# A change to a kernel

A Trainium2 kernel in raw Bass. Each change is traced through the code before it is run; then its result is given, and at the end why.

## The inputs

From the reference program:

~~~python
D_MODEL = 1024
BATCH = 1
SEQ = 512
DEPTH = 1
CONV_CH = D_MODEL
CONV_K = 31
HEAD_DIM = 128
N_HEADS = D_MODEL // HEAD_DIM
DELTA_W = N_HEADS * HEAD_DIM
SHORT_CONV = 5
N_DIR = 2
CHUNK = 64
D_FF = -(-8 * D_MODEL // (3 * 256)) * 256
PLE_DIM = 256
NORM_EPS = 1e-6
LN_EPS = 1e-5
IN_SIZES = (CONV_CH, CONV_CH, DELTA_W, DELTA_W, DELTA_W, DELTA_W,
            N_DIR * N_HEADS, N_DIR * N_HEADS, D_MODEL, D_MODEL)
IN_TOTAL = sum(IN_SIZES)
POOL_WINDOWS = (2, 4, 8, 16)
POOL_WIDTH = D_MODEL // 2
POOL_GROUP = POOL_WIDTH // len(POOL_WINDOWS)
HEAD_DIM_2 = 64
N_HEADS_2 = (D_MODEL // 2) // HEAD_DIM_2
N_KV_HEADS = 2
ATTN_WIDTH = N_HEADS_2 * HEAD_DIM_2
KV_WIDTH = N_KV_HEADS * HEAD_DIM_2
WINDOW = 128
BLOCK = 128
ROPE_THETA = 500000.0
ROT_DIM = HEAD_DIM_2 // 4
MIX_WIDTH = POOL_WIDTH + ATTN_WIDTH
IN_WIDTH = POOL_WIDTH + ATTN_WIDTH + 2 * KV_WIDTH
D_FF_2 = 2816
EPS = 1e-6
NEG_INF = -1e30
_drawn_inputs = setup_inputs
def setup_inputs(seed=0):
    out = dict(first_inputs(seed))
    for name, value in second_inputs(seed + 1).items():
        if name != "x":
            out[name + "_2"] = value
    return out
def setup_inputs(seed=0):
    import zlib
    import numpy as np
    out = dict(_drawn_inputs(seed))
    spreads = {}
    factors = {'conv_dw_b': 5.456,
     'conv_ln_b': 8.0,
     'delta_norm_g': 3.019,
     'g_pl': 5.85,
     'sinks_2': 5.755,
     'ffn2_post_2': 3.535}
    for name, (base, spread) in spreads.items():
        noise = np.random.default_rng([zlib.crc32(name.encode()), seed]).standard_normal(out[name].shape)
        drawn = base * np.exp(spread * noise) if base else spread * noise
        out[name] = __import__('jax').numpy.asarray(drawn.astype(out[name].dtype))
    for name, factor in factors.items():
        out[name] = (out[name] * factor).astype(out[name].dtype)
    return out
~~~

## The kernel

This version passes the check below. Parts that the changes do not touch are left out, as marked.

~~~python
import numpy as np
import concourse.bass as bass
from concourse import mybir
from contextlib import ExitStack
F32 = mybir.dt.float32
F32R = mybir.dt.float32r
ALU = mybir.AluOpType
ACT = mybir.ActivationFunctionType
P = 128
T = 512
D = 1024
KT = D // P
FT = 2816 // P
KH = FT // 2
H = 8
HH = 4
NC = T // P
# ... lines 18 to 37 left out
def constant_table():
# ... lines 39 to 45 left out
    for lv in range(LEVELS):
        s = 1 << lv
        same = row // (2 * s) == col // (2 * s)
        low = same & (row // s % 2 == 1) & (col // s % 2 == 0)
        up = same & (row // s % 2 == 0) & (col // s % 2 == 1)
        at = C_LVL + lv * 2 * W64
# ... lines 52 to 68 left out
        self.src, self.cols, self.at = [], [], {}
    def add(self, name, src, cols):
        self.at[name] = len(self.src)
        self.src.append(src)
        self.cols.append(cols)
class Outs:
    def __init__(self):
        self.reader, self.at = [], {}
    def add(self, name, reader):
        self.at[name] = len(self.reader)
        self.reader.append(reader)
    def count(self, o):
        return self.reader[:o + 1].count(self.reader[o])
def build(nc, a, out):
    ctx = ExitStack()
    with ctx:
        sems = {}
        def S(name):
            if name not in sems:
                sems[name] = ctx.enter_context(nc.semaphore(name))
            return sems[name]
# ... lines 90 to 92 left out
        def at(name, cols, dtype=F32, offset=None, shape=None):
# ... lines 94 to 103 left out
        a_hi = at("a_hi", KT * T, F32R, shape=[P, KT, T])
        a_lo = at("a_lo", KT * T, F32R, shape=[P, KT, T])
        X_OFF = base[0]
# ... lines 107 to 110 left out
        gate_p = at("gate_p", 59)
        eps_t = gate_p[:, 33:37]
        tmp1 = at("tmp1", T)
        tmp2 = at("tmp2", T)
        sq = at("sq", 2 * T, shape=[P, 2, T])
        acc = at("acc", T)
        rstd = at("rstd", T)
        nst = at("nst", 16, shape=[P, 2, 8])
        ost = at("ost", 8 * NC, shape=[P, 8 * NC])
        R_OFF = base[0]
        ident = consts[:, C_ID:C_ID + P]
        ones = consts[:, C_ONE:C_ONE + P]
        tri = [consts[:, C_TRI + d * P:C_TRI + (d + 1) * P] for d in range(2)]
        id64 = consts[:, C_I64:C_I64 + W64]
        def v(name, t):
            return vec[:, t, VEC.index(name):VEC.index(name) + 1]
# ... lines 127 to 134 left out
        oT = at("oT", KT * T, offset=X_OFF, shape=[P, KT, T])
        gat = at("gat", 6 * 64, shape=[P, 6, NC, 16])
        D_OFF = base[0]
        J = 2 * HH
# ... lines 139 to 193 left out
        pB = ctx.enter_context(nc.psum_tensor("pB", [P, J, P], F32))
        pC = ctx.enter_context(nc.psum_tensor("pC", [P, J, P], F32))
        c0 = pC[:, 0:HH, :].rearrange("p (j a) b -> p (j a b)", a=1).rearrange("p (j c) -> p j c", c=W64)
# ... lines 197 to 202 stand in the diff
        spill_z = nc.dram_tensor("spill_z", [H, P, T], F32, kind="Internal").ap()
        spill_p = nc.dram_tensor("spill_p", [KT, P, T], F32, kind="Internal").ap()
        U = Units()
# ... lines 206 to 239 left out
        for key in MIX:
# ... lines 241 to 245 left out
        O = Outs()
        AUX = {}
        def aux(key, reader):
            O.add(key, reader)
            AUX[key] = len(AUX)
        for t in range(KT):
            O.add(("pl", t), "A")
        for t in range(KT):
# ... lines 254 to 277 stand in the diff
            O.add(("wo", i), "D")
        def ffn_outs(f):
            for m in range(FT):
                O.add(("fg" + f, m), "D")
                O.add(("fu" + f, m), "D")
# ... lines 283 to 298 left out
        for i, key in enumerate(MFILL):
# ... lines 300 to 315 left out
        UNIT = 3 * KT
        assert sum(GAP) == 4 * UNIT and taps_unit * (KT - 2) + 4 * sum(TAP) >= len(TAPS)
        def cslot(t):
            return cacc[:, t, :] if t < 2 else cpad[:, t - 2, 0:T]
        def csum_in(t):
            return oT[:, KT - 1] if t == KT - 1 else cslot(t)
        def wait(eng, name, value):
            if not isinstance(value, int) or value > 0:
                eng.wait_ge(S(name), value)
        def ev_wait(eng, key):
            o = O.at[key]
            eng.wait_ge(S("ev" + O.reader[o]), O.count(o))
        def unit_out(eng, key, n=None):
            eng.wait_ge(S("gemm"), (U.at[key] if n is None else n) + 1)
        def aux_out(eng, key):
# ... lines 331 to 336 stand in the diff
        pb2 = pB[:, :, :].rearrange("p (b h k) c -> p b h k c", b=2, h=2)
# ... lines 338 to 352 left out
        tmps = (tmp1, tmp2)
        SETS = ["h", "conv", "o", "ffn0", "pg", "ffn1", "mix", "out", "ffn2"]
        def set_count(s, t):
            return SETS.index(s) * KT + t + 1
        block = ctx.enter_context(nc.Block())
        @block.sync
        def _(sp):
# ... lines 360 to 364 left out
            def side(t, src, ready):
                sp.wait_ge(S(ready[0]), ready[1])
                sp.dma_start(tmps[t % 2][:], src).then_inc(S(f"side{t % 2}"), 16)
            def ev(key):
                return ("ev" + O.reader[O.at[key]], O.count(O.at[key]))
            sp.dma_start(praw[:], a["p"]).then_inc(S("in_p"), 16)
            load(0)
            sp.dma_start(xin[:], a["x"]).then_inc(S("in_x"), 16)
            sp.dma_start(consts[:], a["consts"]).then_inc(S("in_c"), 16)
            sp.dma_start(vec[:], a["vec"]).then_inc(S("in_v"), 16)
            load(1)
            sp.dma_start(swt[:], a["swt"]).then_inc(S("in_s"), 16)
            sp.dma_start(gate_p[:], a["gate_p"]).then_inc(S("in_g"), 16)
            for n in range(2, U.at[("fg0", 0)] + 4):
# ... lines 379 to 388 stand in the diff
                            sp.wait_ge(S("o_acc"), 8)
                        else:
                            sp.wait_ge(S("yv"), t - 1)
                        sp.dma_start(gst[:, t % 2], spill_g[KT + t]).then_inc(S(f"sgb{t % 2}"), 16)
# ... lines 393 to 395 left out
                if n == U.at[("glb", 5)]:
                    sp.wait_ge(S("plf"), KT)
                    sp.dma_start(spill_p.rearrange("t p n -> p t n"), ptile[:]).then_inc(S("spp"), 16)
# ... lines 399 to 421 left out
        def _(pe):
            def begin(key):
                o = O.at[key]
                if o >= 2:
                    q = o - 2
                    pe.wait_ge(S("ev" + O.reader[q]), O.count(q))
                return pg[:, o % 2, :]
# ... lines 429 to 438 left out
            def fresh(s):
                return ("a_lo", set_count(s, 0))
# ... lines 441 to 444 left out
            def unit(key, act=None, part=None, ready=None):
                n = U.at[key]
                if part is None or part[0] == 0:
                    pe.wait_ge(S("w_lo"), n + 1)
                    begin(key)
                ins = products(n, act or act_a(), KT, bank(key), w_tile, part, ready=ready)
                if part is None or part[1] == UNIT:
                    ins.then_inc(S("gemm"), 1)
            def column_sums(key, src, lhs=ones):
                pe.matmul(begin(key), lhs, src, start=True, stop=True).then_inc(S("aux"), 1)
            def token_sums(dst, srcs):
                for c in range(NC):
                    for q, src in enumerate(srcs):
                        ins = pe.matmul(dst[:, c:c + 1], src[:, c * P:(c + 1) * P], ones[:, 0:1], start=q == 0,
                                        stop=q == len(srcs) - 1)
                return ins
            def spread(dst, factors):
                for c in range(NC):
                    ins = pe.matmul(dst[:, c * P:(c + 1) * P], factors[:, c:c + 1].to_broadcast([P, P]), ident,
                                    start=True, stop=True)
                return ins
# ... lines 466 to 495 left out
            for c in range(NC):
                tok = slice(c * P, (c + 1) * P)
                for k in range(KT):
                    for p_, (b, w) in enumerate(((a_hi, w_hi), (a_lo, w_hi), (a_hi, w_lo))):
                        ins = pe.matmul(dst[:, c * 32:(c + 1) * 32], b[:, k, tok],
# ... lines 501 to 512 stand in the diff
                    pe.wait_ge(S("s_upd"), NC - 1)
                for hh in range(HH + 1):
# ... lines 515 to 520 stand in the diff
                            ins = token_sums(nb[:, NC * i:NC * i + NC], (sq[:, i, :],))
                        ins.then_inc(S("l2s"), 1)
                    if hh < HH:
                        unit(("qkv", 3 * h + 1))
                    if hh:
                        pe.wait_ge(S("l2i"), h)
# ... lines 527 to 534 stand in the diff
                        for c in range(NC):
                            ins = pe.transpose(trb[:, 0, c * P:(c + 1) * P], kT[:, hh - 1, c * P:(c + 1) * P], ident)
                        ins.then_inc(S("trp"), 1)
                        pe.wait_ge(S("silu"), 3 * h)
                        for c in range(NC):
                            ins = pe.transpose(trb[:, 1, c * P:(c + 1) * P],
                                               sacc[:, (h - 1) % 2, 2, c * P:(c + 1) * P], ident)
# ... lines 542 to 548 stand in the diff
                    return pe.transpose(dst, src, id64[s, :])
# ... lines 550 to 558 left out
            def delta(R):
                half, r = divmod(R, NC)
                prob = [(j, j // HH, j % HH, chunk(j // HH, r)) for j in range(J)]
                wait(pe, "g_all", 1)
                wait(pe, "o_acc", R)
                if r == 0:
                    pe.wait_ge(S("trc"), 2 * HH * (half + 1))
                for j, d, hh, c in prob:
                    g_col = gat[:, 0, c, d * 8 + HH * half + hh:d * 8 + HH * half + hh + 1]
                    ins = pe.matmul(pA[:, j, :], g_col.to_broadcast([P, P]), tri[d], start=True, stop=True)
                ins.then_inc(S("grow"), 1)
                for j, d, hh, c in prob:
                    tok = slice(c * P, (c + 1) * P)
                    ins = pe.matmul(pB[:, j, :], kT[:, hh, tok], kT[:, hh, tok], start=True, stop=True)
# ... lines 573 to 643 left out
            qkv(0)
# ... lines 645 to 667 stand in the diff
            def ffn(f, nu, s):
                def step(i):
                    for j in range(4):
# ... lines 671 to 683 left out
                        products(U.at[(nm, j // 2)], act_a(), KT, dst, w_tile,
                                 (NORM_AT, UNIT) if first and j == 1 else None,
                                 ready=fresh(s) if first and j == 0 else None).then_inc(S("gemm"), 1)
# ... lines 687 to 790 left out
        def _(act):
# ... lines 792 to 810 left out
            def root(nu):
                act.wait_ge(S("nsum"), nu + 1)
                act.activation(nst[:, 0, 0:NC], nb[:, 0:NC], ACT.Sqrt, scale=1.0 / (P * NORMS[nu]),
                               bias=eps_t[:, 0:1]).then_inc(S("root"), 1)
            def high_o(h):
                act.wait_ge(S("on_z"), h + 1)
                act.activation(a_hi[:, h], oT[:, h], ACT.Copy).then_inc(S("a_hi"), 1)
# ... lines 818 to 847 left out
            act.activation(gat[:, 5, 0, :], gate_p[:, 0:16], ACT.Exp).then_inc(S("gA"), 1)
            act.wait_ge(S("gD"), 1)
            act.activation(gat[:, 2], gat[:, 3], ACT.Exp).then_inc(S("gA"), 1)
            act.wait_ge(S("gA"), 2)
# ... lines 852 to 867 stand in the diff
                    unit_out(act, key)
                    if h == 0 and i == 0:
                        act.wait_ge(S("a_lo"), KT)
                        act.wait_ge(S("spp"), 16)
                    wait(act, "stap", SK * (3 * (h - 1) + i + 1))
                    act.activation(pad[:, i, SP_:SP_ + T], bank(key), ACT.Copy).then_inc(S("evA"), 1)
                    after(key)
                def silu(h, i):
                    act.wait_ge(S("stap"), SK * (3 * h + i + 1))
                    y = sacc[:, h % 2, i]
                    act.activation(y, y, ACT.Silu).then_inc(S("silu"), 1)
                    if i < 2:
# ... lines 880 to 885 stand in the diff
                        if hh == 0 and half:
# ... lines 887 to 892 stand in the diff
                        for i, s in enumerate((float(P), 1.0)):
# ... lines 894 to 901 stand in the diff
                    if hh:
                        if half and hh == 1:
# ... lines 904 to 906 left out
                        for i, dst in enumerate((ktok, vtok)):
# ... lines 908 to 926 stand in the diff
            def delta(R):
                half, r = divmod(R, NC)
                act.wait_ge(S("pre"), 3 * R + 1)
                wait(act, "o", R)
                act.activation(qd[:], pA[:], ACT.Exp).then_inc(S("eg"), 1)
                act.wait_ge(S("pre"), 3 * R + 2)
                act.activation(en[:], en[:], ACT.Exp, scale=-1.0).then_inc(S("en"), 1)
                act.wait_ge(S("pre"), 3 * R + 3)
                act.activation(et[:], et[:], ACT.Exp).then_inc(S("et"), 1)
                act.wait_ge(S("L"), R + 1)
                wait(act, "ls", LEVELS * R)
                act.activation(lc[lo], en[lo, :, lo], ACT.Copy)
                act.activation(lc[hi_], en[hi_, :, hi_], ACT.Copy).then_inc(S("lc"), 1)
                gap(R, 0)
                gap(R, 1)
                for lv in range(1, LEVELS):
                    act.wait_ge(S("y"), LEVELS * R + lv + 1)
                    act.activation(yb[:], c0, ACT.Copy).then_inc(S("ycp"), 1)
                    gap(R, 2 * lv)
                    gap(R, 2 * lv + 1)
                act.wait_ge(S("yf"), R + 1)
                act.activation(yb[lo, 0:HH], c0[lo, 0:HH], ACT.Copy)
                act.activation(yb[hi_, HH:J], c0[hi_, HH:J], ACT.Copy).then_inc(S("ycp"), 1)
                gap(R, 12)
                gap(R, 13)
                act.wait_ge(S("wt"), R + 1)
                act.activation(kb[:, 0:HH], pA[:, 0:HH], ACT.Copy, scale=-1.0)
                act.activation(kb[:, HH:J], pA[:, HH:J], ACT.Copy, scale=-1.0).then_inc(S("wtcp"), 1)
                gap(R, 14)
                gap(R, 15)
                act.wait_ge(S("vn"), R + 1)
                act.activation(bv[:, 0:HH], pB[:, 0:HH], ACT.Copy)
                act.activation(bv[:, HH:J], pB[:, HH:J], ACT.Copy).then_inc(S("vcp"), 1)
                gap(R, 16)
                gap(R, 17)
            qkv(0)
# ... lines 963 to 997 stand in the diff
                act.wait_ge(S("yv"), t + 1)
                act.activation(yb_hi[:, t], ya[:, t], ACT.Copy).then_inc(S("yb_hi"), 1)
            def xset(s, t, g, nu):
                act.activation(a_hi[:, t], x[:, t], ACT.Copy, scale=v(g, t)).then_inc(S("a_hi"), 1)
                square(nu, t, x[:, t])
            for t in range(KT):
                after(("wo", t))
                ev_wait(act, ("wo", t))
# ... lines 1006 to 1125 left out
        def _(dve):
# ... lines 1127 to 1139 left out
                dve.tensor_copy(rstd[:], nb).then_inc(S("rstd"), 1)
                dve.wait_ge(S("rstd"), nu + 1)
            def low(s, t, src, scale=None):
                dve.wait_ge(S("a_hi"), set_count(s, t))
                if scale is None:
                    ins = dve.tensor_tensor(a_lo[:, t], src, a_hi[:, t].bitcast(F32), ALU.subtract)
                else:
                    ins = dve.scalar_tensor_tensor(a_lo[:, t], src, scale, a_hi[:, t].bitcast(F32),
                                                   ALU.mult, ALU.subtract)
                ins.then_inc(S("a_lo"), 1)
# ... lines 1150 to 1190 left out
                dve.tensor_tensor(cpad[:, t, CP:CP + T], bank(("gla", t)), tmps[t % 2][:], ALU.mult)\
# ... lines 1192 to 1206 left out
            dve.tensor_tensor(gat[:, 2], ab[:, :, 0:16], dt, ALU.add).then_inc(S("gd"), 1)
            dve.tensor_copy(gat[:, 1], ab[:, :, 16:32]).then_inc(S("evD"), 1)
            dve.wait_ge(S("gd"), 1)
            dve.scalar_tensor_tensor(gat[:, 3], gat[:, 2], -1.0, gat[:, 2], ALU.mult, ALU.min).then_inc(S("gd"), 1)
            dve.wait_ge(S("gd"), 2)
            dve.tensor_scalar(gat[:, 0], gat[:, 2], 0.0, None, ALU.max).then_inc(S("gD"), 1)
            dve.wait_ge(S("gD"), 1)
            dve.wait_ge(S("gA"), 3)
            dve.tensor_tensor(gat[:, 0], gat[:, 0], gat[:, 4], ALU.add).then_inc(S("gD"), 1)
# ... lines 1216 to 1224 stand in the diff
                    ev_wait(dve, ("qkv", n))
                    if h == 0 and i == 0:
# ... lines 1227 to 1229 left out
                    if i < 2:
                        wait(dve, "qk_fin", 2 * (h - 2) + i + 1)
                    else:
                        wait(dve, "trp", 2 * (h - 1))
# ... lines 1234 to 1241 left out
                for hh in range(HH + 1):
                    h = HH * half + hh
                    if hh < HH:
                        after(("qkv", 3 * h))
                        if hh == 0 and half:
                            dve.wait_ge(S("o"), 4)
                            dve.memset(pad[:, :, 0:SP_], 0.0)
# ... lines 1249 to 1257 stand in the diff
                        for i, dst in enumerate((qT, kT)):
                            dve.wait_ge(S("l2f"), 2 * (h - 1) + i + 1)
                            if half and hh == 1:
                                dve.wait_ge(S("qdm"), 4)
                            dve.tensor_tensor(dst[:, hh - 1], sacc[:, (h - 1) % 2, i], l2b[:, i], ALU.mult)\
                                .then_inc(S("qk_fin"), 1)
                    if hh < HH:
# ... lines 1265 to 1280 stand in the diff
            def delta(R):
                half, r = divmod(R, NC)
                def scal(k, j):
                    d, hh = divmod(j, HH)
# ... lines 1285 to 1287 left out
                if r == 0:
                    dve.wait_ge(S("g_all"), 1)
                    dve.wait_ge(S("trc"), 2 * HH * (half + 1))
                wait(dve, "o", R)
                for d in range(2):
                    sl, q = slice(d * HH, d * HH + HH), d * 8 + HH * half
                    ins = dve.tensor_tensor(et[:, sl], pA[:, sl], gat[:, 2, chunk(d, r), q:q + HH].unsqueeze(2)
                                            .to_broadcast([P, HH, P]), ALU.subtract)
                ins.then_inc(S("pre"), 1)
                dve.wait_ge(S("pre"), 3 * R + 1)
                wait(dve, "vn", R)
# ... lines 1299 to 1304 stand in the diff
                    ins = dve.scalar_tensor_tensor(en[:, j], pB[:, j], scal(1, j), en[:, j], ALU.mult, ALU.mult)
                ins.then_inc(S("L"), 1)
# ... lines 1307 to 1312 left out
                dve.tensor_tensor(ub[:], i64, c0, ALU.subtract).then_inc(S("u_upd"), 1)
# ... lines 1314 to 1367 left out
            for R in range(4):
# ... lines 1369 to 1401 stand in the diff
                dve.wait_ge(S(f"sgb{t % 2}"), 16 * (t // 2 + 1))
                dve.tensor_tensor(gst[:, t % 2], bank(("do", t)), gst[:, t % 2], ALU.mult).then_inc(S("evD"), 1)
                ev_wait(dve, ("do", t))
                dve.tensor_tensor(ya[:, t], ya[:, t], gst[:, t % 2], ALU.add).then_inc(S("yv"), 1)
                dve.wait_ge(S("yb_hi"), t + 1)
                dve.tensor_tensor(yb_lo[:, t], ya[:, t], yb_hi[:, t].bitcast(F32), ALU.subtract)\
                    .then_inc(S("yb_lo"), 1)
# ... lines 1409 to 1415 stand in the diff
                def step(i):
                    for q in range(2):
                        n = U.at[("fg" + f, q)]
                        du = O.at[("fu" + f, q)]
# ... lines 1420 to 1428 left out
                        dve.tensor_tensor(tmp1[:], bg, rstd[:], ALU.mult).then_inc(S("evD"), 1)
# ... lines 1430 to 1433 left out
                        dve.tensor_tensor(tmp2[:], bu, rstd[:], ALU.mult).then_inc(S("evD"), 1)
# ... lines 1435 to 1529 left out
                dve.tensor_tensor(dst, bank(key), rstd[:], ALU.mult).then_inc(S("evD"), 1)
# ... lines 1531 to 1545 left out
            def bias(s):
# ... lines 1547 to 1560 left out
                dve.tensor_tensor(sml[:, 3, s], sml[:, 1, s], nsink[:, i], ALU.subtract).then_inc(S("bias"), 1)
# ... lines 1562 to 1612 left out
        def _(pool):
# ... lines 1614 to 1617 left out
                    pool.tensor_tensor(acc[:], acc[:], sq[:, t % 2, :], ALU.add).then_inc(S("add"), 1)
            def delta(R):
                half, r = divmod(R, NC)
                def toks(k, d):
                    q = d * 8 + HH * half
                    return gat[:, k, chunk(d, r), q:q + HH].unsqueeze(2).to_broadcast([P, HH, P])
                def level(lv):
                    pool.wait_ge(S("lc"), R + 1)
                    wait(pool, "y", LEVELS * R + lv - 1)
                    if lv == 2:
                        pool.wait_ge(S("u_upd"), LEVELS * R + 1)
                    q = C_LVL + lv * 2 * W64
                    mask = quad(consts[:, q:q + 2 * W64], 2).unsqueeze(2).to_broadcast([P, 2, HH, W64])
                    pool.tensor_tensor(ls[:, lv % 2].rearrange("p (d h) c -> p d h c", d=2),
                                       lc[:].rearrange("p (d h) c -> p d h c", d=2), mask, ALU.mult)\
                        .then_inc(S("ls"), 1)
                level(0)
                level(1)
                pool.wait_ge(S("et"), R + 1)
                for d in range(2):
                    s = slice(d * HH, d * HH + HH)
                    ins = pool.tensor_tensor(et[:, s], et[:, s], tri[d].unsqueeze(1).to_broadcast([P, HH, P]), ALU.mult)
                ins.then_inc(S("etm"), 1)
                pool.wait_ge(S("eg"), R + 1)
                for d in range(2):
                    s, c = slice(d * HH, d * HH + HH), chunk(d, r)
                    ins = pool.tensor_tensor(qd[:, s], qd[:, s], qT[:, :, c * P:(c + 1) * P], ALU.mult)
                ins.then_inc(S("qdm"), 1)
                pool.wait_ge(S("g_k"), 1)
                wait(pool, "s", (NC - 1) * half + r)
                wait(pool, "vn", R)
                level(2)
                for dst, src, k, name, lv in ((kb, ktok, 3, "kb", 3), (bv, vtok, 1, "bv", 4), (kt, ktok, 4, "kt", 5)):
                    if name != "kb":
                        wait(pool, "o", R)
                    for d in range(2):
                        ins = pool.tensor_tensor(dst[:, d * HH:d * HH + HH], src[:, :, chunk(d, r), :], toks(k, d),
                                                 ALU.mult)
                    ins.then_inc(S(name), 1)
                    level(lv)
# ... lines 1658 to 1674 left out
            for R in range(4):
                if R == 0:
                    pool.wait_ge(S("g_all"), 1)
# ... lines 1678 to 1681 left out
            for t in range(1, KT):
                wait(pool, "csum", t - 1)
                pool.tensor_tensor(acc[:], cslot(0) if t == 1 else acc[:], csum_in(t), ALU.add)\
                    .then_inc(S("csum"), 1)
# ... lines 1686 to 1692 stand in the diff
                adds(nu)
            pool.wait_ge(S("uzero"), 1)
            for g in reversed(range(PT_)):
                ev_wait(pool, ("mu", g))
                wait(pool, "wd", PT_ - 1 - g)
# ... lines 1698 to 1709 left out
def kernel(**inputs):
# ... lines 1711 to 1739 left out
    w2, half = f["w_in_2"][0], D // 2
# ... lines 1741 to 1771 left out
~~~

## The check

Each version is built for the chip and then run in the instruction-level simulator with its race detector on. The run must end, and the outputs must be finite and agree with the reference within bounds. A version can fail by a data race, a semaphore race, a deadlock, NaN or inf, wrong values, a read of memory that it has not written, or a refusal by the build. The simulator fills memory that was never written with NaN and refuses most reads of bytes that still belong to an earlier tile.

## Change 1, to the kernel above

~~~diff
--- before.py
+++ after.py
@@ -197,6 +197,7 @@
         ctr = pB[:, 0:HH, :].rearrange("p (j a) b -> p (j a b)", a=1).rearrange("p (j c) -> p j c", c=W64)
         l2b = pC[:, :, :].rearrange("p (b k) c -> p b (k c)", b=2)
         trb = pA[:, :, :].rearrange("p (b k) c -> p b (k c)", b=2)
+        nb2 = pB[:, 0:HH, :].rearrange("p j c -> p (j c)")
         nb = pB[:, HH:J, :].rearrange("p j c -> p (j c)")
         c1 = pC[:, HH:J, :].rearrange("p (j a) b -> p (j a b)", a=1).rearrange("p (j c) -> p j c", c=W64)
         spill_g = nc.dram_tensor("spill_g", [16, P, T], F32, kind="Internal").ap()
@@ -254,24 +255,23 @@
             O.add(("glb", t), "A")
             O.add(("gla", t), "D")
         O.add(("ab",), "D")
-        aux(("gc",), "A")
         def qkv_outs(half):
             for q in range(3 * HH):
                 O.add(("qkv", 3 * HH * half + q), "A")
+                if q == half == 0:
+                    aux(("gc",), "A")
+                if half and q == 6:
+                    aux(("mean",), "A")
+            if half:
+                aux(("var",), "A")
         qkv_outs(0)
         for i in range(16):
             O.add(("gate", i), "A")
         qkv_outs(1)
-        aux(("mean",), "A")
-        for i in range(4):
-            O.add(("z", i), "A")
-        aux(("var",), "A")
-        for i in range(4, 8):
+        for i in range(8):
             O.add(("z", i), "A")
         for i in range(8):
             O.add(("co", i), "D")
-        for h in range(H):
-            aux(("on", h), "D")
         for i in range(8):
             O.add(("do", i), "D")
         for i in range(8):
@@ -331,6 +331,8 @@
             eng.wait_ge(S("aux"), AUX[key] + 1)
         def bank(key):
             return pg[:, O.at[key] % 2, :]
+        def onb(h):
+            return (trb, l2b)[h // 2 % 2][:, h % 2]
         def quad(ap, n=HH):
             return ap.rearrange("p (n c) -> p n c", n=n)
         pa2 = pA[:, :, :].rearrange("p (b h k) c -> p b h (k c)", b=2, h=2)
@@ -379,10 +381,10 @@
                 for t in range(KT):
                     if n == U.at[("co", max(t - 1, 0))] + 4:
                         if t < 2:
-                            sp.wait_ge(S(f"spill{t}"), 16 * 12)
-                        side(t, spill_g[t], ("spill1", 16 * 12) if t < 2 else ev(("co", t - 2)))
-                    if n == U.at[("do", 0)] + 4:
-                        side(t, spill_z[t], ev(("co", 6 + t)) if t < 2 else ("on_z", t - 1))
+                            sp.wait_ge(S(f"spill{t}"), 16 * 10)
+                        side(t, spill_g[t], ("spill1", 16 * 10) if t < 2 else ev(("co", t - 2)))
+                    if n == U.at[("do", 0)] + 4 and t >= HH:
+                        side(t, spill_z[t], ev(("co", 2 + t)) if t < 6 else ("on_z", t - 1))
                     if n == U.at[("do", max(t - 1, 0))] + 4:
                         if t < 2:
                             sp.wait_ge(S("s_upd"), 6)
@@ -501,12 +503,18 @@
                                         w[:, n % 2, k * 32:(k + 1) * 32],
                                         start=k == 0 and p_ == 0, stop=k == KT - 1 and p_ == 2)
             ins.then_inc(S("gemm"), 1)
-            pe.wait_ge(S("g_raw"), 1)
-            dst = begin(("gc",))
-            for d in range(2):
-                pe.matmul(quad(dst[:, 0:64], NC)[:, :, d * 8:d * 8 + 8], tri[d], gat[:, 0, :, d * 8:d * 8 + 8],
-                          start=True, stop=True)
-            pe.matmul(quad(dst[:, 64:128], NC), ones, gat[:, 0], start=True, stop=True).then_inc(S("aux"), 1)
+            def decay_sums():
+                pe.wait_ge(S("g_raw"), 1)
+                dst = begin(("gc",))
+                for d in range(2):
+                    pe.matmul(quad(dst[:, 0:64], NC)[:, :, d * 8:d * 8 + 8], tri[d], gat[:, 0, :, d * 8:d * 8 + 8],
+                              start=True, stop=True)
+                pe.matmul(quad(dst[:, 64:128], NC), ones, gat[:, 0], start=True, stop=True).then_inc(S("aux"), 1)
+            def output_sums(h0, h1):
+                for h in range(h0, h1):
+                    pe.wait_ge(S("onsq"), h + 1)
+                    b, c = (nb2, tmps) if h < HH else (nb, (sq[:, 0, :], sq[:, 1, :]))
+                    token_sums(b[:, NC * (h % HH):NC * (h % HH) + NC], (c[h % 2],)).then_inc(S("ons"), 1)
             def qkv(half):
                 if half:
                     pe.wait_ge(S("o_acc"), NC)
@@ -515,6 +523,14 @@
                     h = HH * half + hh
                     if hh < HH:
                         unit(("qkv", 3 * h))
+                    if h == 0:
+                        decay_sums()
+                    if half and hh == 2:
+                        pe.wait_ge(S("csum"), KT - 1)
+                        column_sums(("mean",), acc[:])
+                    if half and hh == HH:
+                        pe.wait_ge(S("cva"), KT - 1)
+                        column_sums(("var",), rstd[:])
                     if hh:
                         pe.wait_ge(S("l2sq"), 2 * h)
                         for i in range(2):
@@ -527,8 +543,16 @@
                         wait(pe, "qk_fin", 2 * (h - 1))
                         for i in range(2):
                             spread(l2b[:, i], nst[:, 1, NC * i:NC * i + NC]).then_inc(S("l2f"), 1)
+                    if half and hh == 0:
+                        output_sums(0, 2)
                     if hh < HH:
                         unit(("qkv", 3 * h + 2))
+                    if half and hh == 0:
+                        output_sums(2, HH)
+                    if half and hh:
+                        pe.wait_ge(S("on_r"), 1)
+                        wait(pe, "on_g", hh - 1)
+                        spread(nb2, ost[:, NC * (hh - 1):NC * hh]).then_inc(S("onf"), 1)
                     if hh:
                         pe.wait_ge(S("qk_fin"), 2 * h)
                         wait(pe, "trc", 2 * (h - 1))
@@ -542,7 +566,7 @@
                         ins.then_inc(S("trp"), 1)
             def gap(R, g):
                 for key, q, e in parts(R, g):
-                    unit(key, part=(q, e))
+                    unit(key, part=(q, e), ready=fresh("conv") if key == ("co", 0) else None)
             halves = (slice(0, W64), slice(W64, P))
             def turned(dst, src, s):
                 if s == halves[0]:
@@ -645,23 +669,18 @@
             for R in range(4):
                 delta(R)
             qkv(1)
-            pe.wait_ge(S("csum"), KT - 1)
-            column_sums(("mean",), acc[:])
-            delta(4)
-            pe.wait_ge(S("cva"), KT - 1)
-            column_sums(("var",), rstd[:])
-            delta(5)
-            pe.wait_ge(S("a_lo"), set_count("conv", KT - 1))
-            delta(6)
-            delta(7)
-            for h in range(H):
-                pe.wait_ge(S("onsq"), h + 1)
-                token_sums(nb[:, NC * h:NC * h + NC], (sq[:, h % 2, :],)).then_inc(S("ons"), 1)
-            pe.wait_ge(S("on_r"), 1)
-            for h in range(H):
-                spread(begin(("on", h)), ost[:, NC * h:NC * h + NC]).then_inc(S("aux"), 1)
-            for t in range(KT):
-                unit(("do", t), ready=None if t else fresh("o"))
+            for R in range(4, 8):
+                delta(R)
+            output_sums(HH, H)
+            for t in range(2):
+                unit(("do", t), part=(0, UNIT // 2), ready=fresh("o"))
+            pe.wait_ge(S("on_r"), 2)
+            for h in range(HH, H):
+                spread(onb(h), ost[:, NC * h:NC * h + NC]).then_inc(S("onf"), 1)
+            for t in range(2):
+                unit(("do", t), part=(UNIT // 2, UNIT), ready=fresh("o"))
+            for t in range(2, KT):
+                unit(("do", t))
             for t in range(KT):
                 unit(("wo", t), ((lambda k: yb_hi[:, k, :]), (lambda k: yb_lo[:, k, :])),
                      ready=None if t else ("yb_lo", 1))
@@ -852,16 +871,17 @@
             act.activation(gat[:, 4], gat[:, 2], ACT.Ln, bias=1.0).then_inc(S("gA"), 1)
             ev_wait(act, ("ab",))
             act.activation(gat[:, 1], gat[:, 1], ACT.Sigmoid).then_inc(S("gA"), 1)
-            aux_out(act, ("gc",))
-            b = bank(("gc",))
-            act.activation(gat[:, 2], quad(b[:, 0:64], NC), ACT.Copy).then_inc(S("gA"), 1)
-            act.activation(gat[:, 4], quad(b[:, 64:128], NC), ACT.Copy).then_inc(S("evA"), 1)
-            act.wait_ge(S("gA"), 5)
-            act.activation(gat[:, 3], gat[:, 2], ACT.Exp).then_inc(S("gA"), 1)
-            ev_wait(act, ("gc",))
-            act.activation(gat[:, 5], gat[:, 4], ACT.Exp).then_inc(S("gA"), 1)
-            act.wait_ge(S("gD"), 3)
-            act.activation(gat[:, 4], gat[:, 4], ACT.Exp).then_inc(S("g_all"), 1)
+            def decay_factors():
+                aux_out(act, ("gc",))
+                b = bank(("gc",))
+                act.activation(gat[:, 2], quad(b[:, 0:64], NC), ACT.Copy).then_inc(S("gA"), 1)
+                act.activation(gat[:, 4], quad(b[:, 64:128], NC), ACT.Copy).then_inc(S("evA"), 1)
+                act.wait_ge(S("gA"), 5)
+                act.activation(gat[:, 3], gat[:, 2], ACT.Exp).then_inc(S("gA"), 1)
+                ev_wait(act, ("gc",))
+                act.activation(gat[:, 5], gat[:, 4], ACT.Exp).then_inc(S("gA"), 1)
+                act.wait_ge(S("gD"), 3)
+                act.activation(gat[:, 4], gat[:, 4], ACT.Exp).then_inc(S("g_all"), 1)
             def qkv(half):
                 def padded(h, i):
                     key = ("qkv", 3 * h + i)
@@ -880,6 +900,21 @@
                         act.wait_ge(S("silu"), 3 * h + i + 1)
                         wait(act, "l2s", h)
                         act.activation(sq[:, i, :], y, ACT.Square).then_inc(S("l2sq"), 1)
+                def head_squares(h0, h1):
+                    for g in range(h0, h1):
+                        act.wait_ge(S("o_acc"), NC)
+                        if g < 2:
+                            act.wait_ge(S(f"spill{g}"), 16 * 8)
+                        else:
+                            act.wait_ge(S("ons"), g - 1)
+                        act.activation(tmps[g % 2][:], oT[:, g], ACT.Square).then_inc(S("onsq"), 1)
+                def conv_squares(t0, t1):
+                    for t in range(t0, t1):
+                        act.wait_ge(S("xc"), t + 1)
+                        if t > 2:
+                            act.wait_ge(S("cva"), t - 2)
+                        act.activation(rstd[:] if t == 0 else tmps[t % 2][:], cslot(t), ACT.Square)\
+                            .then_inc(S("cvs"), 1)
                 for hh in range(HH + 1):
                     h = HH * half + hh
                     if hh < HH:
@@ -887,6 +922,19 @@
                             act.wait_ge(S("o"), 4)
                             act.wait_ge(S("s_upd"), 3)
                         padded(h, 0)
+                    if h == 0:
+                        decay_factors()
+                    if half and hh == 0:
+                        head_squares(0, 2)
+                    if half and hh == 2:
+                        aux_out(act, ("mean",))
+                        act.activation(acc[:], bank(("mean",)), ACT.Copy, scale=1.0 / D).then_inc(S("evA"), 1)
+                    if half and hh == 3:
+                        conv_squares(0, 4)
+                    if half and hh == HH:
+                        aux_out(act, ("var",))
+                        act.activation(acc[:], bank(("var",)), ACT.Sqrt, scale=1.0 / D, bias=eps_t[:, 3:4])\
+                            .then_inc(S("evA"), 1)
                     if hh:
                         silu(h - 1, 2)
                         act.wait_ge(S("l2s"), h)
@@ -894,8 +942,16 @@
                             c = slice(NC * i, NC * i + NC)
                             ins = act.activation(nst[:, 0, c], nb[:, c], ACT.Sqrt, scale=s, bias=eps_t[:, 1 + i:2 + i])
                         ins.then_inc(S("l2r"), 1)
+                    if half and hh == 1:
+                        act.wait_ge(S("ons"), HH)
+                        act.activation(ost[:, 0:HH * NC], nb2[:, 0:HH * NC], ACT.Sqrt, scale=1.0 / P,
+                                       bias=eps_t[:, 0:1]).then_inc(S("on_root"), 1)
                     if hh < HH:
                         padded(h, 1)
+                        if half and hh == 0:
+                            head_squares(2, HH)
+                        if half and hh == 3:
+                            conv_squares(4, KT)
                         silu(h, 0)
                         padded(h, 2)
                         silu(h, 1)
@@ -908,19 +964,33 @@
                             act.wait_ge(S("trp"), 2 * (h - 1) + i + 1)
                             act.activation(dst[:, hh - 1], quad(trb[:, i], NC), ACT.Copy).then_inc(S("trc"), 1)
             spilled = [0]
+            CA = {1: (0, 1), 3: (2,), 5: (3,), 7: (4,), 9: (5,), 11: (6,), 15: (7,)}
             def gap(R, g):
+                if R == 5:
+                    for t in CA.get(g, ()):
+                        act.wait_ge(S("xn"), t + 1)
+                        act.activation(cslot(t), cslot(t), ACT.Silu, scale=v("ln_g", t), bias=v("ln_b", t))\
+                            .then_inc(S("ca"), 1)
                 for key in filled(R, g):
                     after(key)
                     if key[0] == "co":
                         continue
                     k = spilled[0]
                     spilled[0] += 1
-                    if k >= 2:
+                    if k < 2:
+                        ev_wait(act, ("gla", 6 + k))
+                    elif k < 16:
                         act.wait_ge(S(f"spill{k % 2}"), 16 * (k // 2))
+                    elif k < 18:
+                        act.wait_ge(S("cva"), KT - 1)
+                    elif k < 22:
+                        act.wait_ge(S("on_z"), k - 17)
                     else:
-                        ev_wait(act, ("gla", 6 + k))
+                        act.wait_ge(S(f"spill{k % 2}"), 16 * (k // 2 - 2))
                     func, dst = (ACT.Sigmoid, spill_g[key[1]]) if key[0] == "gate" else (ACT.Silu, spill_z[key[1]])
                     act.activation(tmps[k % 2][:], bank(key), func).then_inc(S("evA"), 1)
+                    if key[0] == "z" and key[1] < HH:
+                        continue
                     ev_wait(act, key)
                     act.dma_start(dst, tmps[k % 2][:]).then_inc(S(f"spill{k % 2}"), 16)
             lo, hi_ = slice(0, W64), slice(W64, P)
@@ -963,35 +1033,22 @@
             for R in range(4):
                 delta(R)
             qkv(1)
-            aux_out(act, ("mean",))
-            act.activation(acc[:], bank(("mean",)), ACT.Copy, scale=1.0 / D).then_inc(S("evA"), 1)
-            for t in range(KT):
-                act.wait_ge(S("xc"), t + 1)
-                if t > 2:
-                    act.wait_ge(S("cva"), t - 2)
-                act.activation(rstd[:] if t == 0 else sq[:, t % 2, :], cslot(t), ACT.Square).then_inc(S("cvs"), 1)
-            delta(4)
-            aux_out(act, ("var",))
-            act.activation(acc[:], bank(("var",)), ACT.Sqrt, scale=1.0 / D, bias=eps_t[:, 3:4]).then_inc(S("evA"), 1)
-            delta(5)
-            for t in range(KT):
-                act.wait_ge(S("xn"), t + 1)
-                act.activation(cslot(t), cslot(t), ACT.Silu, scale=v("ln_g", t), bias=v("ln_b", t))\
-                    .then_inc(S("ca"), 1)
-            for t in range(KT):
-                act.wait_ge(S("ca"), t + 1)
-                act.activation(a_hi[:, t], cslot(t), ACT.Copy).then_inc(S("a_hi"), 1)
-            delta(6)
-            delta(7)
-            for h in range(H):
-                act.wait_ge(S("o_acc"), 8)
-                if h >= 2:
+            for R in range(4, 8):
+                if R == 6:
+                    for t in range(KT):
+                        act.wait_ge(S("ca"), t + 1)
+                        act.activation(a_hi[:, t], cslot(t), ACT.Copy).then_inc(S("a_hi"), 1)
+                delta(R)
+            act.wait_ge(S("o_acc"), 8)
+            for h in range(HH, H):
+                if h >= HH + 2:
                     act.wait_ge(S("ons"), h - 1)
                 act.activation(sq[:, h % 2, :], oT[:, h], ACT.Square).then_inc(S("onsq"), 1)
+                high_o(h - HH)
             act.wait_ge(S("ons"), H)
-            act.activation(ost[:], nb[:, 0:8 * NC], ACT.Sqrt, scale=1.0 / P, bias=eps_t[:, 0:1])\
+            act.activation(ost[:, HH * NC:], nb[:, 0:HH * NC], ACT.Sqrt, scale=1.0 / P, bias=eps_t[:, 0:1])\
                 .then_inc(S("on_root"), 1)
-            for h in range(H):
+            for h in range(HH, H):
                 high_o(h)
             for t in range(KT):
                 after(("do", t))
@@ -1216,9 +1273,15 @@
             dve.wait_ge(S("gD"), 2)
             ea = gat[:, 5, 0, :].unsqueeze(1).to_broadcast([P, NC, 16])
             dve.scalar_tensor_tensor(gat[:, 0], gat[:, 0], -1.0, ea, ALU.mult, ALU.mult).then_inc(S("g_raw"), 1)
-            dve.wait_ge(S("gA"), 7)
-            dve.tensor_tensor(gat[:, 4], gat[:, 4], gat[:, 2], ALU.subtract).then_inc(S("gD"), 1)
-            dve.tensor_tensor(gat[:, 3], gat[:, 3], gat[:, 1], ALU.mult).then_inc(S("g_k"), 1)
+            def decay_rest():
+                dve.wait_ge(S("gA"), 7)
+                dve.tensor_tensor(gat[:, 4], gat[:, 4], gat[:, 2], ALU.subtract).then_inc(S("gD"), 1)
+                dve.tensor_tensor(gat[:, 3], gat[:, 3], gat[:, 1], ALU.mult).then_inc(S("g_k"), 1)
+            def scaled(h, factors):
+                dve.wait_ge(S("onf"), h + 1)
+                dve.scalar_tensor_tensor(oT[:, h], oT[:, h], gate_p[:, 32:33], factors, ALU.mult, ALU.mult)\
+                    .then_inc(S("on_g"), 1)
+                dve.wait_ge(S("on_g"), h + 1)
             def qkv(half):
                 def short_taps(h, i):
                     n = 3 * h + i
@@ -1249,9 +1312,14 @@
                             dve.memset(pad[:, :, SP_ + T:], 0.0).then_inc(S("pzero"), 1)
                             dve.wait_ge(S("pzero"), 2)
                         short_taps(h, 0)
+                    if h == 0:
+                        decay_rest()
                     if hh:
                         dve.wait_ge(S("l2r"), h)
                         dve.reciprocal(nst[:, 1], nst[:, 0]).then_inc(S("l2i"), 1)
+                    if half and hh == 1:
+                        dve.wait_ge(S("on_root"), 1)
+                        dve.reciprocal(ost[:, 0:HH * NC], ost[:, 0:HH * NC]).then_inc(S("on_r"), 1)
                     if hh < HH:
                         after(("qkv", 3 * h + 1))
                     if hh:
@@ -1265,16 +1333,33 @@
                         short_taps(h, 1)
                         after(("qkv", 3 * h + 2))
                         short_taps(h, 2)
+                    if half and hh:
+                        scaled(hh - 1, nb2)
+                    if half and hh == 2:
+                        ev_wait(dve, ("mean",))
+                        for t in range(KT):
+                            dve.tensor_tensor(cslot(t), csum_in(t), acc[:], ALU.subtract).then_inc(S("xc"), 1)
+            XN = (2, 4, 6, 8, 10, 12, 14, 16)
             def gap(R, g):
                 done = [] if g % 2 and g < len(GAP) - 1 else \
                     [key for q in range(max(g - 2 + g % 2, 0), g + g % 2) for key in filled(R, q)]
                 for key in done:
                     after(key)
+                    t = key[1]
                     if key[0] == "co":
-                        t = key[1]
                         unit_out(dve, key)
                         dve.wait_ge(S(f"side{t % 2}"), 16 * (t // 2 + 1))
                         dve.tensor_tensor(ya[:, t], bank(key), tmps[t % 2][:], ALU.mult).then_inc(S("evD"), 1)
+                    if key[0] == "z" and t < HH:
+                        ev_wait(dve, key)
+                        dve.tensor_tensor(oT[:, t], oT[:, t], tmps[t % 2][:], ALU.mult).then_inc(S("on_z"), 1)
+                if R == 4 and g == 1:
+                    ev_wait(dve, ("var",))
+                    dve.reciprocal(rstd[:], acc[:]).then_inc(S("rv"), 1)
+                    dve.wait_ge(S("rv"), 1)
+                if R == 4 and g in XN:
+                    t = XN.index(g)
+                    dve.tensor_tensor(cslot(t), cslot(t), rstd[:], ALU.mult).then_inc(S("xn"), 1)
                 if R < 4:
                     taps(TAP[g])
             lo_, hi_ = slice(0, W64), slice(W64, P)
@@ -1299,6 +1384,9 @@
                 dve.tensor_scalar(en[:], et[:], 0.0, None, ALU.max).then_inc(S("pre"), 1)
                 dve.wait_ge(S("pre"), 3 * R + 2)
                 dve.tensor_scalar(et[:], et[:], 0.0, None, ALU.min).then_inc(S("pre"), 1)
+                if R == 6:
+                    for t in range(KT):
+                        low("conv", t, cslot(t))
                 dve.wait_ge(S("gram"), R + 1)
                 dve.wait_ge(S("en"), R + 1)
                 for j in range(J):
@@ -1369,33 +1457,19 @@
                 delta(R)
             assert done_taps[0] == len(TAPS)
             qkv(1)
-            ev_wait(dve, ("mean",))
-            for t in range(KT):
-                dve.tensor_tensor(cslot(t), csum_in(t), acc[:], ALU.subtract).then_inc(S("xc"), 1)
-            delta(4)
-            ev_wait(dve, ("var",))
-            dve.reciprocal(rstd[:], acc[:]).then_inc(S("rv"), 1)
-            dve.wait_ge(S("rv"), 1)
-            for t in range(KT):
-                dve.tensor_tensor(cslot(t), cslot(t), rstd[:], ALU.mult).then_inc(S("xn"), 1)
-            delta(5)
-            for t in range(KT):
-                low("conv", t, cslot(t))
-            delta(6)
-            delta(7)
-            dve.wait_ge(S("on_root"), 1)
-            dve.reciprocal(ost[:], ost[:]).then_inc(S("on_r"), 1)
-            for h in range(H):
-                aux_out(dve, ("on", h))
-                dve.scalar_tensor_tensor(oT[:, h], oT[:, h], gate_p[:, 32:33], bank(("on", h)), ALU.mult, ALU.mult)\
-                    .then_inc(S("evD"), 1)
-                ev_wait(dve, ("on", h))
-                dve.wait_ge(S(f"side{h % 2}"), 16 * (4 + h // 2 + 1))
-                dve.tensor_tensor(oT[:, h], oT[:, h], tmps[h % 2][:], ALU.mult).then_inc(S("on_z"), 1)
-                if h >= 2:
-                    low("o", h - 2, oT[:, h - 2])
-            low("o", H - 2, oT[:, H - 2])
-            low("o", H - 1, oT[:, H - 1])
+            for R in range(4, 8):
+                delta(R)
+            for h in range(HH):
+                low("o", h, oT[:, h])
+            dve.wait_ge(S("on_root"), 2)
+            dve.reciprocal(ost[:, HH * NC:], ost[:, HH * NC:]).then_inc(S("on_r"), 1)
+            for h in range(HH, H + 1):
+                if h < H:
+                    scaled(h, onb(h))
+                    dve.wait_ge(S(f"side{h % 2}"), 16 * (4 + (h - HH) // 2 + 1))
+                    dve.tensor_tensor(oT[:, h], oT[:, h], tmps[h % 2][:], ALU.mult).then_inc(S("on_z"), 1)
+                if h > HH:
+                    low("o", h - 1, oT[:, h - 1])
             for t in range(KT):
                 after(("do", t))
                 unit_out(dve, ("do", t))
@@ -1409,7 +1483,7 @@
             for t in range(KT):
                 after(("wo", t))
                 unit_out(dve, ("wo", t))
-                dve.wait_ge(S(f"side{t % 2}"), 16 * (8 + t // 2 + 1))
+                dve.wait_ge(S(f"side{t % 2}"), 16 * (6 + t // 2 + 1))
                 dve.tensor_tensor(x[:, t], bank(("wo", t)), tmps[t % 2][:], ALU.add).then_inc(S("evD"), 1)
                 low("ffn0", t, x[:, t], v("g_ffn", t))
             def ffn(f, nu, g):
@@ -1686,7 +1760,7 @@
             for t in range(1, KT):
                 pool.wait_ge(S("cvs"), t + 1)
                 wait(pool, "cva", t - 1)
-                pool.tensor_tensor(rstd[:], rstd[:], sq[:, t % 2, :], ALU.add).then_inc(S("cva"), 1)
+                pool.tensor_tensor(rstd[:], rstd[:], tmps[t % 2][:], ALU.add).then_inc(S("cva"), 1)
             for R in range(4, 8):
                 delta(R)
             for nu in range(2, 8):
~~~

### Trace

1. Hunks in order.
 - `nb2`: names pB[:, 0:HH], one PSUM bank of 512 fp32; `nb` is the other pB bank.
 - Outs: `gc`, `mean` and `var` move among the qkv outputs; the `on` entries go.
 - `onb`: picks trb (pA) or l2b (pC).
 - sync: spill counts become 16 * 10, and spill_z is reloaded only for t >= 4.
 - PE qkv: gains `decay_sums`, `output_sums`, mean, var and `spread(nb2, ...)`.
 - PE gap and tail: `ready` for co 0, split `do` units.
 - ACT: `decay_factors`, `head_squares`, `conv_squares`, a new spill wait ladder, conv Silu in gaps, tail for heads 4..7.
 - DVE: `decay_rest`, `scaled`, mean subtraction in qkv, xn and on_z in gaps, low("conv") in delta(6), a new tail, side count 6.
 - Pool: reads tmps instead of sq.

2. Does the Outs order match the order of the PE's `begin` calls? Half 0: qkv 0, gc, qkv 1; the PE runs unit(qkv 0), then `decay_sums` when h == 0. Half 1: mean follows q == 6, which is qkv 18; the PE sends it after unit(3h) with h = 6, hh = 2. var follows qkv 23; the PE sends it at hh == HH. ACT evicts in the same order, and aux counts 1, 2, 3 agree. Closed.

3. Can `decay_factors` deadlock? ACT waits gD 3, which `decay_rest` raises after short_taps(0, 0); that needs evA of qkv 0, already given. `decay_rest` waits gA 7, raised by ACT just before its gD wait. No cycle.

4. tmps in `head_squares`: g = 0, 1 wait spill >= 16 * 8, and 16 gates make 8 stores per buffer, so the buffers are free. g = 2 waits ons 1, g = 3 waits ons 2, and `output_sums(0, 2)` sits between qkv units 13 and 14. Unit 13's bank needs gate 15 evicted, unit 14's needs qkv 12; both precede. Closed.

5. `conv_squares` reuses tmps without a wait at t = 1 and 2. ACT waited `ons >= HH` at hh == 1, so the PE has finished reading head squares 2 and 3. t = 3 waits cva 1, t = 7 waits cva 5. Closed by that ons wait.

6. Spill ladder: k = 16, 17 wait cva 7. k = 18 waits on_z 1, the reader of z0 in tmp1's partner tmp0; k = 21 waits on_z 4. k = 20 stores z4 as the ninth store of tmp0, and k = 22 waits 16 * (11 - 2) = 144, which is nine. Two z stores per buffer give ten in all, matching 16 * 10. Side counts: 4 per buffer for co, 2 for z 4..7, hence 6 before wo. These agree.

7. `nb2` sums: single-matmul groups in pB bank 0. At the start of qkv(1) the PE waits o_acc 4 and s_upd 3. ACT reads `nb2` after ons 4, DVE inverts ost and raises on_r, and only then does `spread(nb2, ost[...])` overwrite the bank. Each spread covers NC * 128 = 512 columns, the whole bank. First trip hh = 1: on_r 1, on_g 0, spread, onf 1; DVE `scaled(0, nb2)` reads, on_g 1. Middle trip hh = 2: `wait(pe, "on_g", hh - 1)` needs 1, so the read of trip 1 is over. Last trip hh = 4: waits on_g 3, spreads head 3, onf 4; DVE `scaled(3, nb2)` waits onf 4 and reads.

8. Who waits for that last read, on_g 4, before pB bank 0 is written again? The PE after its last spread: `pe.wait_ge(S("qk_fin"), 2 * h)` with h = 8 needs 16; transposes into trb; trp. Then delta(4): `wait(pe, "g_all", 1)`, `wait(pe, "o_acc", R)` needs 4, `trc` needs 16, matmuls into pA with `grow`, then directly `ins = pe.matmul(pB[:, j, :], kT[:, hh, tok], kT[:, hh, tok], ...)` for j = 0..7. The lines from the head of delta to this matmul are all printed, and none names on_g.

9. Does qk_fin 16 cover it indirectly? On DVE at hh = 4 the two `qk_fin` increments come in the `if hh:` block, and `if half and hh: scaled(hh - 1, nb2)` stands after it. So qk_fin 16 fires before `scaled(3)` and says nothing of it.

10. Does trc 16 cover it? trc is raised by ACT copies of trb. At hh = 4 ACT's printed waits are aux, stap through silu(7, 2), l2s and trp. stap 24 comes from short taps at hh = 3, before `scaled(3)`. `if half and hh == 1` does not run at hh = 4. o_acc 4 belongs to delta(3), g_all to the start. DVE's next signal after `scaled(3)` is `pre` of delta(4), and the PE does not wait on it before the Gram matmuls.

11. So the DVE read of pB[:, 0:4] by `scaled(3)` and the PE write of pB[:, 0..3] in delta(4) have no order between them. They share bytes, hence bank and quadrants. The Trainium skill (PSUM page) says a TensorE write and a VectorE read of one bank and quadrant at once raise PSUM_COLLISION, and that such accesses must be guarded by semaphores. In usual timing the ACT copies delay the PE, but delay is no dependency.

12. The reverse hazards close: the read follows the spread by onf 4, and before the change the reads of l2b were guarded by qk_fin, which the new read lacks.

13. Tail: `output_sums(HH, H)` writes `nb` after onsq, behind o_acc 8; the spreads into pA and pC wait on_r 2. `scaled(4..7)` waits onf 5..8. The split `do` units 0 and 1 hold banks 0 and 1 with no other output begun between. low("conv") in delta(6) waits a_hi set counts that ACT raises before its delta(6). The full exits of ACT and DVE deltas are left out, so nothing rests on them.

14. No deadlock, bad count or unwritten read appears in the printed lines. The one fault is step 11: after the fourth head, the PE may rewrite pB bank 0 with no wait on on_g 4. The race detector should report this missing order in the first delta of half 1, ahead of any value comparison.

Verdict before the run: it fails with a data race (chance of passing: 14 in 100).

### Result

The version failed with a data race.

~~~text
PsumBankConflict: PSUM bank conflict (core 0): PE WRITE(pB) and the earlier DVE READ(pB) both use PSUM bank 4, partitions 0-31, and nothing orders them: the earlier instruction is DVE instruction #642 and engine PE is only synchronized with DVE instructions through #641.
Prior Instruction I-13551 : DVE TensorScalarPtr wait:S[onf]>=4 out=[dt.float32@oT_72_set+1536:[[4096, 128], [1, 512]]] in=[dt.float32@oT_72_set+1536:[[4096, 128], [1, 512]], dt.float32@gate_p_58_set+32:[[59, 128], [1, 1]], dt.float32@pB_set:[[1024, 128], [1, 512]]] op0=AluOpType.mult reverse0=False op1=AluOpType.mult reverse1=False apply_transpose=False is_tensor_scalar_addr=False is_scalar_tensor_tensor=True is_tensor_tensor_scan=False negate_second_output=False  update:S[on_g]++1
Current Instruction I-4138 :  PE Matmult out=[dt.float32@pB_set:[[1024, 128], [1, 128]]] in=[dt.float32@kT_69_set:[[2048, 128], [1, 128]], dt.float32@kT_69_set:[[2048, 128], [1, 128]]] start_tensor_calc=True stop_tensor_calc=True tile_size=(128, 128) tile_position=(0, 0) 
~~~

## Trying a fix

Step 11 found this fault. The message's DVE instruction #642, waiting `onf` 4 and raising `on_g`, is `scaled(3, nb2)`; the PE write is the first Gram matmul of delta(4), synchronized only through #641. The repair can make the PE wait for `on_g` 4 before that write.

~~~diff
--- before.py
+++ after.py
@@ -592,4 +592,6 @@
                     ins = pe.matmul(pA[:, j, :], g_col.to_broadcast([P, P]), tri[d], start=True, stop=True)
                 ins.then_inc(S("grow"), 1)
+                if R == NC:
+                    pe.wait_ge(S("on_g"), HH)
                 for j, d, hh, c in prob:
                     tok = slice(c * P, (c + 1) * P)
~~~

The wait orders all later pB writes after the fourth scaled read. It cannot form a cycle: `scaled(3, nb2)` needs only `onf` 4, which the PE raised earlier, and the matmuls into pA stay ahead of the wait. The fifth `on_g` comes from the same engine, after delta(7), so it cannot disturb the count. The remaining risk is a second fault, likely in the tail where `high_o` reuses a_hi behind left-out lines. Chance of passing: 85 in 100.

The patched version passed the check.

The run confirms that a wait on `on_g` 4 before the Gram matmuls of delta(4) removes the reported conflict; the patched version was not run on a chip. The patch cures the fault and keeps every part of the change. It gives up only the freedom of those matmuls to start before `scaled(3, nb2)` ends; the matmuls into pA stay ahead of the wait. The doubt about `high_o` rests on left-out lines, and the check reported nothing there.

## Why change 1 failed

The deciding rule is on the Trainium skill's PSUM page: two engines on one bank and quadrant must be semaphore-guarded, otherwise an overlap raises PSUM_COLLISION and spoils reads. A chip is exposed to that harm.

Before the change the same Gram matmuls were safe, because the head factors were read from `bank(("on", h))` after all deltas.

The trace in hindsight. Steps 8 to 11 decided it.

Step 5 is false in "reuses tmps without a wait at t = 1 and 2": `act.wait_ge(S("xc"), t + 1)` runs on every trip, so those wait xc 2 and 3; only the cva wait is absent. Step 10 is false in "stap 24": for `silu(7, 2)` the value is SK * 24. Step 6 is false in "tmp1's partner tmp0": `tmps = (tmp1, tmp2)`, so z0 (k = 16) lies in `tmps[0]`, which is tmp1 itself, and there is no tmp0. Step 13 is false in that the exit of ACT's delta is left out: that delta is printed whole, down to `gap(R, 17)`; it is DVE's whose end is missing. None of these touches the finding.

The counts onf 4, on_g 3, qk_fin 16, trc 16, 16 * 10 and side 6 hold on recount. The patched version shows that the points weighed in steps 3 to 7 and 13 raise no failure in the simulator. Step 13 leaves the unprinted end of DVE's delta open.

To carry over. When an engine's read of a PSUM bank is added at the end of a loop, after the signal that used to mark that loop's PSUM reads as done, look for a wait on the new read's own semaphore, or on a later signal that implies the read is done, before another engine's next access to that bank and quadrant, the last trip included.
